# A change to a kernel

A Trainium2 kernel in raw Bass. Each change is traced through the code before it is run; then its result is given, and at the end why.

## The inputs

From the reference program:

~~~python
D_MODEL = 1024
BATCH = 1
SEQ = 512
DEPTH = 1
DEC_BATCH = 1
DEC_SEQ = 2048
PAST_LEN = 128
HEAD_DIM = 64
N_HEADS = 8
N_KV_HEADS = 2
ATTN_W = N_HEADS * HEAD_DIM
KV_W = N_KV_HEADS * HEAD_DIM
CONV_W = D_MODEL - ATTN_W
CONV_GROUPS = 8
CONV_K = 31
WINDOW = 128
BLOCK = 128
D_FF = 2816
FFN_CONV_K = 3
IN_W = ATTN_W + 2 * KV_W + 2 * CONV_W
NEG_INF = -1e30
kernel_name = "hymba_swa_conformer_convffn_encoder"
_drawn_inputs = setup_inputs
def setup_inputs(seed: int = 0) -> dict:
    key = jax.random.key(seed)
    ks = jax.random.split(key, 20)
    f32 = jnp.float32
    nrm = lambda k, shape, s: jax.random.normal(k, shape, dtype=f32) * s
    L = DEPTH
    return {
        "x_prompt": nrm(ks[0], (BATCH, SEQ, D_MODEL), 1.0),
        "x_sample": nrm(ks[1], (DEC_BATCH, DEC_SEQ, D_MODEL), 1.0),
        "norm1_g": 1.0 + nrm(ks[2], (L, D_MODEL), 0.02),
        "w_in": nrm(ks[3], (L, D_MODEL, IN_W), D_MODEL ** -0.5),
        "q_norm_g": 1.0 + nrm(ks[4], (L, HEAD_DIM), 0.02),
        "k_norm_g": 1.0 + nrm(ks[5], (L, HEAD_DIM), 0.02),
        "attn_sink": nrm(ks[6], (L, N_HEADS), 0.5),
        "conv_dw_w": nrm(ks[7], (L, CONV_K, CONV_W), CONV_K ** -0.5),
        "conv_dw_b": nrm(ks[8], (L, CONV_W), 0.02),
        "conv_ln_g": 1.0 + nrm(ks[9], (L, CONV_W), 0.02),
        "conv_ln_b": nrm(ks[10], (L, CONV_W), 0.02),
        "w_out": nrm(ks[11], (L, D_MODEL, D_MODEL), D_MODEL ** -0.5),
        "norm2_g": 1.0 + nrm(ks[12], (L, D_MODEL), 0.02),
        "ffn_w_gate": nrm(ks[13], (L, D_MODEL, D_FF), D_MODEL ** -0.5),
        "ffn_w_up": nrm(ks[14], (L, D_MODEL, D_FF), D_MODEL ** -0.5),
        "ffn_dw_w": nrm(ks[15], (L, FFN_CONV_K, D_FF), FFN_CONV_K ** -0.5),
        "ffn_dw_b": nrm(ks[16], (L, D_FF), 0.02),
        "ffn_w_down": nrm(ks[17], (L, D_FF, D_MODEL), D_FF ** -0.5),
    }
def setup_inputs(seed=0):
    import zlib
    import numpy as np
    out = dict(_drawn_inputs(seed))
    spreads = {}
    factors = {'norm1_g': 5.109,
     'q_norm_g': 8.0,
     'k_norm_g': 8.0,
     'attn_sink': 4.739,
     'conv_dw_b': 11.722,
     'conv_ln_g': 19.151,
     'conv_ln_b': 17.843,
     'norm2_g': 4.075,
     'ffn_dw_b': 5.963}
    for name, (base, spread) in spreads.items():
        noise = np.random.default_rng([zlib.crc32(name.encode()), seed]).standard_normal(out[name].shape)
        drawn = base * np.exp(spread * noise) if base else spread * noise
        out[name] = __import__('jax').numpy.asarray(drawn.astype(out[name].dtype))
    for name, factor in factors.items():
        out[name] = (out[name] * factor).astype(out[name].dtype)
    return out
~~~

## The kernel

This version passes the check below. Parts that the changes do not touch are left out, as marked.

~~~python
from contextlib import ExitStack
import numpy as np
import concourse.bass as bass
from concourse import mybir
F32 = mybir.dt.float32
F32R = mybir.dt.float32r
ALU = mybir.AluOpType
ACT = mybir.ActivationFunctionType
P = 128
D_MODEL = 1024
PROMPT, SAMPLE = 512, 2048
TOKENS = PROMPT + SAMPLE
HEADS, KV_HEADS, HEAD_DIM = 8, 2, 64
GROUP = HEADS // KV_HEADS
ATTN_W = HEADS * HEAD_DIM
KV_W = KV_HEADS * HEAD_DIM
CONV_W = D_MODEL - ATTN_W
TAPS = 31
HALO = TAPS // 2
WINDOW = 128
D_FF = 2816
FFN_TAPS = 3
KT = D_MODEL // P
CT = CONV_W // P
FT = D_FF // P
AT = ATTN_W // P
TB = 512
CHUNKS = TOKENS // TB
BLOCKS = TB // P
BAND = 3 * P
PROJ = 2 * CT + 2 + AT
NORMED = 1 + AT
F_V, F_GLU = NORMED, NORMED + 1
# ... lines 34 to 41 stand in the diff
TH = TC + 2
TQ = TP + 2
PAD_SPANS = ((0, 1), (1 + PROMPT, 1), (2 + TOKENS, PAD_COLS - TOKENS - 2))
ZERO_STORES = 4 + 2 * len(PAD_SPANS)
EDGES_AT, PADS_AT = 4, 31
# ... lines 47 to 53 stand in the diff
PROMPT_U = PROMPT + 2 * HALO
U_COLS = PROMPT_U + SAMPLE + 2 * HALO
def window_start(w):
    return TC * min(w, PLAIN) + TP * max(w - PLAIN, 0)
def needs_chunk(w):
    col = min(window_start(w + 1) + 1, TOKENS + 1)
    return 0 if col <= PROMPT + 1 else min(CHUNKS - 1, 1 + (col - PROMPT - 2) // TB)
# ... lines 61 to 71 stand in the diff
    START[_p] = len(SLOT)
    if _p[0] == "A":
# ... lines 74 to 81 stand in the diff
OUTPUT = {}
for _n, _s in enumerate(SLOT):
# ... lines 84 to 88 left out
        OUTPUT[_s] = len(OUTPUT)
OUTPUTS = list(OUTPUT)
A_OUTPUTS = OUTPUT["A", CHUNKS - 1, PROJ - 1] + 1
WEIGHT = [s[2] + (PROJ if s[0] == "O" else 0) if s[0] in "AO" else None for s in SLOT]
STORES = [s[0] in "AO" and WEIGHT.index(WEIGHT[n]) == n for n, s in enumerate(SLOT)]
# ... lines 94 to 103 stand in the diff
def kts(c, n):
# ... lines 105 to 107 left out
def band_blocks(c):
    return (1 if c in (0, 1) else 0), BLOCKS + 2 - (1 if c in (0, CHUNKS - 1) else 0)
# ... lines 110 to 119 left out
PE_SIDE = {n: [] for n in range(SLOTS + 1)}
ACT_SIDE = {n: [] for n in range(SLOTS + 1)}
DVE_SIDE = {n: [] for n in range(SLOTS + 1)}
POOL_SIDE = {n: [] for n in range(SLOTS + 1)}
# ... lines 124 to 128 left out
for _c in range(CHUNKS):
    _b = AT_SLOT["A", _c, 0]
    if _c + 1 < CHUNKS:
        for _f, _t in ((2, 0), (4, 2)):
# ... lines 133 to 137 left out
        for _p, _f in enumerate((7, 8, 10, 11)):
# ... lines 139 to 153 left out
for _c in range(CHUNKS):
# ... lines 155 to 157 left out
    for _k in range(KT):
        DVE_SIDE[_n2[_k]].append(("norm2", _c, _k))
        POOL_SIDE[_n2[_k]].append(("norm2", _c, _k))
for _c in range(CHUNKS):
# ... lines 162 to 174 left out
    for _j in range(CT):
        ACT_SIDE[_l + _at[8] + _j].append(("ln_swish", _c, _j))
        DVE_SIDE[_l + _at[8] + _j].append(("ln_low", _c, _j))
        POOL_SIDE[_l + _at[8] + _j].append(("ln_store", _c, _j))
for _N in range(BLOCKS * CHUNKS):
    _c, _n, _ks = block_of(_N)
    _b = block_slot(_N)
    if _n == 0:
        POOL_SIDE[_b - 2].append(("load_kv", _c))
        ACT_SIDE[_b - (2 if _c == 0 else 1)].append(("k_high", _c))
        DVE_SIDE[_b - (2 if _c == 0 else 1)].append(("k_low", _c))
    if _N > 0:
        POOL_SIDE[_b - 4].append(("load_q", _c, _n))
    ACT_SIDE[_b - (2 if _n else 1)].append(("attn_q_high", _N))
    DVE_SIDE[_b - (2 if _n else 1)].append(("attn_q_low", _N))
    for _t in range(GROUP):
# ... lines 191 to 193 left out
    DVE_SIDE[_b + 6].append(("denom", _N))
# ... lines 195 to 206 stand in the diff
    kind = SLOT[n][0]
    tile = {"A": 0.4, "O": 1.8, "G": 2.1, "D": 0.6}[kind]
# ... lines 209 to 212 left out
for _c in range(CHUNKS):
# ... lines 214 to 222 left out
        for _i in range(_y - _x + 1):
            CONV_OPS_AT[_x + _i] = (_at + _done[_i], _at + _done[_i + 1])
SHARED = {}
for _n in range(SLOTS):
    for _t in PE_SIDE[_n]:
        if _t[0] in ("norm1", "v_transpose", "norm2", "ln_sum", "ln_var", "values"):
# ... lines 229 to 249 left out
KH = KT // 2
ROW_PAIRS = FT // 2
GROUPS = 2 * ROW_PAIRS
PASSES = [[0]] + [[i, i + 1] for i in range(1, ROW_PAIRS, 2)]
PASS_OF = {i: n for n, p in enumerate(PASSES) for i in p}
A_OF = {1: "A11", 2: "A12", 3: "S4", 4: "A22", 5: "S1", 6: "S2", 7: "S3"}
B_OF = {1: "B11", 2: "B21", 3: "B22", 4: "T4", 5: "T1", 6: "T2", 7: "T3"}
# ... lines 257 to 264 stand in the diff
PROD = []
for _q in range(PAIRS):
    for _i in range(ROW_PAIRS):
        for _s in range(2):
            _g = 2 * _i + _s
# ... lines 270 to 278 left out
PRODS = len(PROD)
Y_PLAIN, H_PLAIN, DN_PLAIN = 2 * KT * PLAIN, FT * PLAIN, 2 * (KT - 1) * PLAIN
# ... lines 281 to 294 left out
ACT_AT = {k: [] for k in range(PRODS + 4)}
DVE_AT = {k: [] for k in range(PRODS + 4)}
for _gi in range(ALL_GROUPS):
    for _e, _p in enumerate((1, 5, 6)):
        ACT_AT[at(_gi, _p) + 1].append(("copy", _gi, _e))
    for _x, _p in enumerate((2, 3, 7)):
# ... lines 301 to 305 left out
    _b = at(_gi - 1, 2) - 2
    for _i, _s in enumerate(SUM_ORDER):
        DVE_AT[_b + _i].append(("sum", _gi, _s))
_t = -LEAD
FIRST_SPLITS = 0
for _k in range(PRODS):
    _t = max(_t, _k - (1 if PROD[_k][0] == "D" and PROD[_k][3] >= DOWN_RING else LEAD))
# ... lines 313 to 318 left out
    for _x, _p in enumerate((2, 3, 7, 4)):
        _t = at(_gi, _p) + 1
# ... lines 321 to 326 left out
    for _x, _p in enumerate((2, 3, 7, 4)):
        _t = at(_gi, _p) + 1
# ... lines 329 to 333 left out
for _k in DOWNS:
    DVE_AT[_k + 1].append(("y_add", _k))
for _gi in range(2, ALL_GROUPS):
    for _a, _k in (("A11", at(_gi - 2, 1)), ("A12", at(_gi - 2, 2)), ("A22", at(max(_gi - 3, 0), 4)), ("A21", at(_gi - 2, 7))):
# ... lines 338 to 340 left out
for _q in range(PAIRS):
    if _q > 0:
        _g = GROUPS * _q - 1
# ... lines 344 to 367 stand in the diff
def u_window(c):
# ... lines 369 to 371 left out
def out_bank(e):
    return e % 3 if e < A_OUTPUTS else (e - A_OUTPUTS + A_OUTPUTS % 3) % 4
# ... lines 374 to 378 left out
def encoder_layer(nc, x, x_tok, w_in, w_out, w_ffn, w_down, w_pass, params, consts, y):
    with ExitStack() as ctx:
# ... lines 381 to 383 left out
        k_d = dram("k_scratch", (P, TOKENS))
        v_d = dram("v_scratch", (TOKENS // P, P, KV_W))
        u_d = dram("u_scratch", (CT, P, U_COLS))
        cat_d = dram("cat_scratch", (CHUNKS, 2, P, KT, TB))
        x2_d = dram("x2_scratch", (KT, P, PAD_COLS))
        h2_d = dram("h2_scratch", (KT, P, PAD_COLS))
# ... lines 390 to 394 left out
        def sem(name):
            return ctx.enter_context(nc.semaphore(name))
        bank = [ctx.enter_context(nc.psum_tensor(f"bank{i}", [P, 512], F32)) for i in range(8)]
# ... lines 398 to 412 left out
        def run(offset, *specs):
            got = []
            for name, shape, dt in specs:
                size = 4 * int(np.prod(shape[1:]))
                assert offset + size <= place_end, (name, offset + size, place_end)
                got.append(nc.alloc_sbuf_tensor_at(name, shape, dt, offset=base0 + offset))
                offset += -(-size // 32) * 32
            return got
        WT = 4 * KT * P
# ... lines 422 to 424 left out
        R_D = 2 * WT * RING
        H = 4 * KT * TB
        R_MID = R_D + 2 * H
        def up(n):
            return -(-n // 32) * 32
        R_Y = R_MID + up(4 * FH * 2 * TC)
        R_SM = R_Y + up(4 * KT * TC)
        R_HW = R_SM + 2 * up(4 * TH) + 2 * up(4 * TC)
        R_SIDE = R_HW + 2 * up(4 * KT * TH)
# ... lines 434 to 440 stand in the diff
        hw_hi, = run(R_HW, ("hw_hi", [P, KT, TH], F32R))
# ... lines 442 to 450 left out
        qk_all, q_inv, q_root, v_raw, rs1, vb, pick, spread, q_sq0, q_sq1 = run(
            R_HW, ("qk", [P, NORMED, TB], F32),
            *[(n, [P, TB], F32) for n in ("q_inv", "q_root", "v_raw", "rs1", "vb")],
            ("pick", [P, PICK_COLS], F32), ("spread", [P, NORMED * P], F32R),
# ... lines 455 to 506 stand in the diff
            p_lo[k], = run(o, (f"part{i}_lo", [P, KH, P], F32R))
# ... lines 508 to 521 left out
        def col(name, i=0):
            return par[:, PARAM_AT[name] + i:PARAM_AT[name] + i + 1]
        s_par = sem("params_loaded")
        s_set = sem("constants_set")
        s_zst = sem("pads_stored")
# ... lines 527 to 530 left out
        s_used = sem("weight_used")
# ... lines 532 to 558 left out
        s_qst = [sem(f"qk_stored{m}") for m in range(NORMED)]
        s_vr = sem("v_copied")
        s_vt = sem("v_transposed")
        s_vst = sem("v_stored")
# ... lines 563 to 567 left out
        s_l = {k: sem(f"ln_{k}") for k in ("added", "sum", "mean", "centred", "squared", "sq_added", "var", "log",
                                           "scale", "scaled", "swish", "hi", "lo")}
        s_lst = [sem(f"ln_stored{i}") for i in range(2)]
        s_shared = sem("shared_bank_read")
        s_kv = sem("kv_loaded")
        s_ql = [sem(f"q_loaded{i}") for i in range(2)]
        s_ahq = sem("attention_input_hi_ready")
        s_alq = sem("attention_input_split")
        s_qk = sem("scores_ready")
# ... lines 577 to 589 left out
        s_ast = sem("attention_stored")
        s_cat = sem("cat_loaded")
        s_xb = [sem(f"residual_loaded{o}") for o in range(KT)]
        s_x2 = sem("x2_ready")
        s_x2q = sem("x2_squared")
# ... lines 595 to 598 left out
        s_x2st = sem("x2_stored")
        s_h2st = sem("h2_stored")
# ... lines 601 to 610 left out
        s_mlo = sem("mid_lo_ready")
        s_yl = [sem(f"y_residual_loaded{i}") for i in range(KT)]
        s_y = sem("y_ready")
        s_yst = [sem(f"y_stored{i}") for i in range(KT)]
# ... lines 615 to 627 left out
        def y_outputs(k):
            q, F, j = PROD[k][1:]
# ... lines 630 to 632 left out
        def gu_index(w, h, i):
            return FT * w + FH * h + i
# ... lines 635 to 641 stand in the diff
        @block.sync
        def _(sp):
# ... lines 644 to 688 left out
            def load_residual(c):
                sp.wait_ge(s_used, START["O", c])
                if c > 0:
                    sp.wait_ge(s_h2st, x2_stores(c - 1))
                else:
# ... lines 694 to 700 stand in the diff
                if w == 0:
                    sp.wait_ge(s_zst, 16 * ZERO_STORES)
                    for m in range(NORMED):
# ... lines 704 to 710 stand in the diff
            def load_y(w, o):
                if w > 0:
                    sp.wait_ge(s_yst[o], 16 * w)
                sp.wait_ge(s_x2st, x2_stores(needs_chunk(w)))
                sp.dma_start(yb[:, o, :], x2_d[o, :, 1 + TC * w:1 + TC * (w + 1)]).then_inc(s_yl[o], 16)
            def load_pair_window(q, b):
                w = PLAIN + 2 * q + (b in ("B12", "B22"))
# ... lines 718 to 725 stand in the diff
                else:
                    sp.wait_ge(s_used, SLOTS + at(GROUPS * q - 1, {"B11": 1, "B21": 2, "B22": 3, "B12": 7}[b]) + 1)
                sp.dma_start(b_raw[b][:], h2_d.rearrange("k p n -> p k n")[:, half:half + KH,
                                                                           window_start(w):window_start(w) + TQ]) \
                  .then_inc(s_hw[B_LOADED.index(b)], 16)
            def load_part(gi, a):
# ... lines 732 to 741 left out
                sp.dma_start(p_raw[part_key(gi, a)][:], w_ffn[2 * f + gi % 2][:, half:half + KH, :]) \
                  .then_inc(s2_w[a in ("A21", "A22")][gi % 2], 16)
# ... lines 744 to 749 stand in the diff
            def load_pair_y(q, i):
                if q > 0:
                    sp.wait_ge(s_yst[i], 16 * (PLAIN + KT * q))
# ... lines 753 to 789 left out
            for n in range(SLOTS):
# ... lines 791 to 797 left out
                if s[0] == "A" and s[1] + 1 < CHUNKS:
# ... lines 799 to 804 left out
                    if f == 2:
                        load_xt(c, 2)
# ... lines 807 to 813 stand in the diff
                    load_window(s[1] + 1, s[3] - 1)
                if s[0] == "G" and s[2] == 0 and s[4] == 1 and 1 <= s[3] < 1 + KT:
                    load_y(s[1], s[3] - 1)
                for c in range(CHUNKS):
                    if n == START["O", c] - 4:
                        load_cat(c, 1)
                    if n == START["O", c] - (6 if c else 3):
# ... lines 821 to 828 stand in the diff
            for a in ("A21", "A22", "A11", "A12"):
# ... lines 830 to 843 left out
        def _(pool):
# ... lines 845 to 858 left out
            def load_conv_window(c, pair_):
# ... lines 860 to 864 left out
                for i in range(2):
                    j = 2 * pair_ + i
                    pool.wait_ge(s_ust[j], 16 * (c + 1 if c in (0, CHUNKS - 1) else c + 2))
                    pool.dma_start(win[i][:], u_d[j, :, u_window(c):u_window(c) + TB + 2 * HALO]).then_inc(s_win[i], 16)
            def load_kv(c):
                if c > 0:
                    pool.wait_ge(s_qk, GROUP * BLOCKS * c)
                    pool.wait_ge(s_pv, BLOCKS * c)
                n0, n1 = band_blocks(c)
                t0 = BLOCKS * c - 1
                stored = c + 1 if c in (0, CHUNKS - 1) else c + 2
                pool.wait_ge(s_qst[0], 16 * stored)
                pool.wait_ge(s_vst, 16 * stored)
                if c > 0:
                    pool.dma_start(kw[:, P * n0:P * n1], k_d[:, P * (t0 + n0):P * (t0 + n1)]).then_inc(s_kv, 16)
                pool.dma_start(vw[:, n0:n1, :], v_d[t0 + n0:t0 + n1].rearrange("n p d -> p n d")).then_inc(s_kv, 16)
            def load_q(c, n):
                N = BLOCKS * c + n
                if N >= 2:
                    pool.wait_ge(s_qk, GROUP * (N - 1))
                for m in range(1, NORMED):
                    pool.wait_ge(s_qst[m], 16 * (c + 1))
# ... lines 887 to 894 left out
            def store_ln(c, j):
                hi, lo = ln_out[j % 2]
                pool.wait_ge(s_l["hi"], CT * c + j + 1)
                pool.dma_start(cat_d[c, 0, :, AT + j, :], hi[:]).then_inc(s_lst[j % 2], 16)
                pool.wait_ge(s_l["lo"], CT * c + j + 1)
# ... lines 900 to 909 stand in the diff
            store_weight(0)
            for n in range(SLOTS + 1):
# ... lines 912 to 923 left out
                            store_y(before[1], o)
                for t in POOL_SIDE[n]:
                    if t[0] == "load_window":
                        load_conv_window(*t[1:])
                    elif t[0] == "load_kv":
                        load_kv(*t[1:])
                    elif t[0] == "load_q":
                        load_q(*t[1:])
                    elif t[0] == "attn_store":
                        store_attn(*t[1:])
# ... lines 934 to 955 left out
        def _(act):
# ... lines 957 to 1048 left out
            def k_high(c):
                if c == 0:
                    act.wait_ge(s_qn, 1)
                    nc.scalar.activation(kw_hi[:, P:P + TB], qk[0], ACT.Copy).then_inc(s_ahq, 1)
                    return
                act.wait_ge(s_kv, 16 + 32 * c)
                n0, n1 = band_blocks(c)
                nc.scalar.activation(kw_hi[:, P * n0:P * n1], kw[:, P * n0:P * n1], ACT.Copy).then_inc(s_ahq, 1)
            def attn_q_high(N):
                if N == 0:
                    act.wait_ge(s_qn, NORMED)
# ... lines 1060 to 1104 left out
            def ln_squares(c, half):
                act.wait_ge(s_l["centred"], c + 1)
                if half:
                    act.wait_ge(s_l["sq_added"], (CT - 1) * c + 1)
# ... lines 1109 to 1114 stand in the diff
                act.wait_ge(s_l["var"], c + 1)
# ... lines 1116 to 1132 left out
            def x2_square(c, o):
                n = KT * c + o
                act.wait_ge(s_x2, n + 1)
                if o >= 2:
# ... lines 1137 to 1143 stand in the diff
                    act.wait_ge(s_h2, KT * c)
# ... lines 1145 to 1148 left out
            def window_high(w, p):
                act.wait_ge(s_hw[p], 16 * (w + 1))
                nc.scalar.activation(hw_hi[:, PK * p:PK * (p + 1), :], hw_raw[:, PK * p:PK * (p + 1), :], ACT.Copy) \
# ... lines 1152 to 1158 stand in the diff
                    for j in range(CT):
                        act.wait_ge(s_ust[j], 16 * CHUNKS)
# ... lines 1161 to 1166 left out
            def mid_high(w, h, i):
# ... lines 1168 to 1183 stand in the diff
                else:
# ... lines 1185 to 1190 left out
            def pair_window_high(q, b):
                if q > 0:
                    act.wait_ge(s_used, SLOTS + at(GROUPS * q - 1, {v: p for p, v in B_OF.items()}[b]) + 1)
                if b in B_LOADED:
# ... lines 1195 to 1203 stand in the diff
                x = (0, 2, 1)[e]
# ... lines 1205 to 1210 left out
            def pair_tap0(gi, x):
# ... lines 1212 to 1215 left out
                else:
                    act.wait_ge(s_used, SLOTS + at(gi, 4) + 1)
# ... lines 1218 to 1223 stand in the diff
                act.wait_ge(s_c3, H_PLAIN + 4 * hidden_pair(gi) + x + 1)
# ... lines 1225 to 1249 left out
            for n in range(SLOTS + 1):
# ... lines 1251 to 1277 left out
                for t in ACT_SIDE[n]:
# ... lines 1279 to 1310 left out
                    elif t[0] == "ln_swish":
# ... lines 1312 to 1322 stand in the diff
                for t in ACT_AT[k]:
# ... lines 1324 to 1336 left out
        def _(dve):
# ... lines 1338 to 1507 left out
            def attn_low(N):
                dve.wait_ge(s_ahi, N + 1)
                nc.vector.tensor_tensor(al[:].bitcast(F32R), bank[SHARE][:].rearrange("p (t q) -> p t q", t=AT),
                                        ah[:], ALU.subtract).then_inc(s_shared, 1)
# ... lines 1512 to 1518 stand in the diff
                dve.wait_ge(s_x2q, KT * c + o + 1)
# ... lines 1520 to 1523 left out
                else:
                    dve.wait_ge(s_n2a, n - 1)
                    nc.vector.tensor_tensor(n2_acc[:], n2_acc[:], sq[o % 2][:], ALU.add).then_inc(s_n2a, 1)
# ... lines 1527 to 1533 stand in the diff
                part = slice(PK * p, PK * (p + 1))
                nc.vector.tensor_tensor(hw_lo[:, part, :], hw_raw[:, part, :], hw_hi[:, part, :].bitcast(F32),
                                        ALU.subtract).then_inc(s_hwlo, 1)
            def gate_conv(w, h, i):
# ... lines 1538 to 1549 left out
                nc.vector.scalar_tensor_tensor(t[:], gb[J % 2][:, 2:TC + 2], col("ffn_w", FFN_TAPS * f + 2), t[:],
                                               ALU.mult, ALU.add).then_inc(s_c3, 1)
# ... lines 1552 to 1558 stand in the diff
                J = gu_index(w, h, i)
                dve.wait_ge(s_mhi, J + 1)
                nc.vector.tensor_tensor(mid[:, i, 1, :], cv[J % 2][:], mid[:, i, 0, :].bitcast(F32), ALU.subtract) \
# ... lines 1562 to 1568 stand in the diff
                    dve.wait_ge(s_yl[o], 16 * (w + 1))
                else:
                    dve.wait_ge(s_y, d_index(w, 0, o) + 1)
                nc.vector.tensor_tensor(yb[:, o, :], bank[out_bank(OUTPUT["D", w, h, o])][:, 0:TC], yb[:, o, :],
                                        ALU.add).then_inc(s_y, 1)
            def part_sum(gi, a):
                n = 4 * gi
                if gi >= 2 and a != "S3":
# ... lines 1577 to 1582 stand in the diff
                        dve.wait_ge(s2_s, n + SUM_ORDER.index(t) + 1)
# ... lines 1584 to 1677 left out
            for n in range(SLOTS + 1):
# ... lines 1679 to 1706 left out
                for t in DVE_SIDE[n]:
# ... lines 1708 to 1737 left out
                    elif t[0] == "ln_low":
# ... lines 1739 to 1749 stand in the diff
                        pair_window_low(*t[1:])
# ... lines 1751 to 1776 left out
        def _(pe):
# ... lines 1778 to 1946 left out
            def values(N):
                c, n, ks = block_of(N)
                pe.wait_ge(s_shared, SHARED["values", N] - 1)
                pe.wait_ge(s_pt, T_SEQ[N, KV_HEADS - 1, ks[-1]] + 1)
                for kt in ks:
                    for g in range(KV_HEADS):
                        rows = slice(HEAD_DIM * g, HEAD_DIM * (g + 1))
                        mm = nc.tensor.matmul(bank[SHARE][rows, :].rearrange("p (t q) -> p t q", t=GROUP),
# ... lines 1955 to 1960 left out
                nc.tensor.matmul(bank[SHARE][:], ones[:], ln_acc[:], start=True, stop=True).then_inc(s_l["sum"], 1)
# ... lines 1962 to 2074 left out
    bias = np.where(dist <= WINDOW, -dist, np.float32(NEG))
# ... lines 2076 to 2133 left out
~~~

## The check

Each version is built for the chip and then run in the instruction-level simulator with its race detector on. The run must end, and the outputs must be finite and agree with the reference within bounds. A version can fail by a data race, a semaphore race, a deadlock, NaN or inf, wrong values, a read of memory that it has not written, or a refusal by the build. The simulator fills memory that was never written with NaN and refuses most reads of bytes that still belong to an earlier tile.

## Change 1, to the kernel above

~~~diff
--- before.py
+++ after.py
@@ -34,8 +34,8 @@
 NORM_ROWS = NORMED * KV_HEADS
 PIECES = 4
 PK = KT // PIECES
-PLAIN, PAIRS = 4, 1
-TP = 406
+PLAIN, PAIRS = 2, 2
+TP = 416
 TC = 2 * -(-(TOKENS + 1 - 2 * PAIRS * TP) // (2 * PLAIN))
 OUT_COLS = TC * PLAIN + 2 * TP * PAIRS
 PAD_COLS = OUT_COLS + 2
@@ -47,7 +47,6 @@
 FH = FT // 2
 GU_TILES = 2 * FH
 D_TILES = KT * FH // KT
-HALF = GU_TILES + D_TILES
 RING = 4
 AHEAD = 2
 NEG = -1e30
@@ -61,11 +60,8 @@
 A_HEAD = F_GLU
 PHASES = [("A", c, 0, PROJ) for c in range(CHUNKS - 1)]
 PHASES += [("A", CHUNKS - 1, 0, A_HEAD), ("O", 0), ("A", CHUNKS - 1, A_HEAD, PROJ)]
-for _w in range(PLAIN):
-    PHASES.append(("F", _w, 0))
-    if _w + 1 < CHUNKS:
-        PHASES.append(("O", _w + 1))
-    PHASES.append(("F", _w, 1))
+PHASES += [("G", 0, 0), ("D", 0, 0), ("O", 1), ("G", 0, 1), ("D", 0, 1), ("O", 2)]
+PHASES += [("G", 1, 0), ("D", 1, 0), ("O", 3), ("G", 1, 1), ("O", 4), ("D", 1, 1)]
 SLOT = []
 START = {}
 for _p in PHASES:
@@ -74,8 +70,9 @@
         SLOT += [("A", _p[1], f) for f in range(_p[2], _p[3])]
     elif _p[0] == "O":
         SLOT += [("O", _p[1], o) for o in range(KT)]
+    elif _p[0] == "G":
+        SLOT += [("G", _p[1], _p[2], i // 2, i % 2) for i in range(GU_TILES)]
     else:
-        SLOT += [("G", _p[1], _p[2], i // 2, i % 2) for i in range(GU_TILES)]
         SLOT += [("D", _p[1], _p[2], i) for i in range(D_TILES)]
 SLOTS = len(SLOT)
 AT_SLOT = {s: n for n, s in enumerate(SLOT)}
@@ -94,10 +91,10 @@
 SPLIT = [s[0] not in "AO" or STORES[n] for n, s in enumerate(SLOT)]
 SPLITS = [sum(SPLIT[:n + 1]) for n in range(SLOTS)]
 STORED = [sum(STORES[n % RING:n + 1:RING]) for n in range(SLOTS)]
-ATTN_AT = {0: (16, 10), 1: (59, 10), 2: (103, 20), 3: (178, 20), 4: (252, 20)}
-CONV_AT = {0: (12, 47), 1: (58, 96), 2: (108, 165), 3: (181, 240), 4: (256, 312)}
+ATTN_AT = {0: (16, 10), 1: (57, 10), 2: (99, 10), 3: (139, 10), 4: (177, 9)}
+CONV_AT = {0: (12, 47), 1: (58, 89), 2: (100, 130), 3: (141, 170), 4: (181, 207)}
 LN_SUM = {c: 1 if c == 1 else 0 for c in CONV_AT}
-LN_STEPS = {c: tuple(LN_SUM[c] + i for i in ((1, 1, 2, 2, 3, 3, 4, 4, 5) if c < 2 else (1, 2, 3, 4, 5, 6, 7, 8, 9)))
+LN_STEPS = {c: tuple(LN_SUM[c] + i for i in (1, 1, 2, 2, 3, 3, 4, 4, 5))
             for c in CONV_AT}
 LN_AT = {c: CONV_AT[c][1] + 1 for c in CONV_AT}
 PAIR_OPS = 2 * TAPS
@@ -195,12 +192,12 @@
     for _g in range(KV_HEADS):
         ACT_SIDE[_b + 6 + _g].append(("normalise", _N, _g))
     for _i, (_g, _k) in enumerate((g, k) for g in range(KV_HEADS) for k in _ks):
-        PE_SIDE[_b + 7 + _i // 2].append(("transpose", _N, _g, _k))
-        ACT_SIDE[_b + 8 + _i // 2].append(("copy_t", _N, _g, _k))
-    PE_SIDE[_b + 10].append(("values", _N))
-    ACT_SIDE[_b + 11].append(("attn_high", _N))
-    DVE_SIDE[_b + 11].append(("attn_low", _N))
-    POOL_SIDE[_b + 11].append(("attn_store", _c, _n))
+        PE_SIDE[_b + 7 + _i // 3].append(("transpose", _N, _g, _k))
+        ACT_SIDE[_b + 8 + _i // 3].append(("copy_t", _N, _g, _k))
+    PE_SIDE[_b + 9].append(("values", _N))
+    ACT_SIDE[_b + 10].append(("attn_high", _N))
+    DVE_SIDE[_b + 10].append(("attn_low", _N))
+    POOL_SIDE[_b + 10].append(("attn_store", _c, _n))
 WORK = {"norm_h": 2.0, "h_low": 1.6, "qk_norm": 1.0, "qk_inverse": 2.3, "qk_low": 0.9, "bias": 2.0, "denom": 0.4, "k_low": 1.4, "attn_q_low": 1.0, "attn_low": 0.9,
         "ln_add": 2.6, "ln_centre": 3.1, "ln_add2": 1.3, "ln_apply": 3.1, "ln_low": 0.8, "norm2": 1.0}
 def conv_room(n):
@@ -257,8 +254,10 @@
 B_ORDER = ["B11", "T1", "T2", "B21", "B22", "T3", "T4"]
 SUM_ORDER = ["S1", "S2", "S3", "S4"]
 SUMS_READ = {"A11": 3, "S1": 2, "S2": 4, "A12": 4, "S4": 4, "S3": 3, "A22": 1}
+WINDOW_STEPS = [(-7, "sum T1"), (-6, "low B11"), (-6, "sum T2"), (-5, "low T1"), (-5, "sum T3"), (-4, "sum T4"),
+                (-3, "low T2"), (-3, "low B21"), (-2, "low B22"), (-1, "low T3"), (0, "low T4")]
 B_LOADED = ["B11", "B12", "B21", "B22"]
-HI_RING, DOWN_RING = 5, 4
+HI_RING, DOWN_RING = 4, 4
 LEAD = 3
 def down_parts(F):
     return 4 * len(PASSES[F])
@@ -344,24 +343,25 @@
         for _b, _p in (("B11", 1), ("B21", 2), ("B22", 3), ("B12", 7)):
             SP_AT[at(_g, _p) + 1].append(("window", _q, _b))
         _n = at(GROUPS * _q, 1)
-        for _i, _t in enumerate(("T1", "T2", "T3", "T4")):
-            DVE_AT[_n - 6 + _i].append(("window_sum", _q, _t))
         for _i, _b in enumerate(B_ORDER):
-            ACT_AT[_n - 6 + _i].append(("window_high", _q, _b))
-            DVE_AT[_n - 6 + _i].append(("window_low", _q, _b))
+            ACT_AT[_n - 7 + _i].append(("window_high", _q, _b))
+        for _i, _w in WINDOW_STEPS:
+            DVE_AT[_n + _i].append(("window_sum" if _w[:3] == "sum" else "window_low", _q, _w[4:]))
     else:
-        for _i, _b in enumerate(B_ORDER[5:]):
+        for _i, _b in enumerate(B_ORDER[4:]):
             ACT_AT[_i].append(("window_high", _q, _b))
             DVE_AT[_i + 1].append(("window_low", _q, _b))
     for _w in range(2):
         SP_AT[at(GROUPS * _q, 2)].append(("y", _q, _w))
-LAST = START["F", PLAIN - 1, 1]
-PAIR_LOADS = {LAST + 10 + i: b for i, b in enumerate(("B11", "B12", "B22", "B21"))}
-PAIR_DVE = {LAST + 17 + i: t for i, t in enumerate((
-    ("window_sum", 0, "T1"), ("window_low", 0, "B11"), ("window_sum", 0, "T2"), ("window_low", 0, "T1"),
-    ("window_sum", 0, "T3"), ("window_sum", 0, "T4"), ("window_low", 0, "T2"), ("window_low", 0, "B21"),
-    ("window_low", 0, "B22"), ("sum", 0, "S1"), ("sum", 0, "S2"), ("sum", 0, "S3"), ("sum", 0, "S4")))}
-PAIR_ACT = {LAST + 17 + i: ("window_high", 0, b) for i, b in zip((0, 2, 3, 4, 5), B_ORDER)}
+LAST = START["G", PLAIN - 1, 1]
+LAST_O = START["O", CHUNKS - 1]
+PAIR_LOADS = {LAST_O + 2: ["B12"], LAST_O + 3: ["B22"], LAST_O + KT - 1: ["B11", "B21"]}
+PAIR_DVE = {LAST_O + KT + i: t for i, t in (
+    (1, [("sum", 0, "S1"), ("sum", 0, "S2"), ("sum", 0, "S3"), ("sum", 0, "S4")]),
+    (2, [("window_sum", 0, "T1")]), (3, [("window_sum", 0, "T2"), ("window_low", 0, "B11")]),
+    (4, [("window_sum", 0, "T3")]), (5, [("window_sum", 0, "T4")]),
+    (6, [("window_low", 0, "T1")]), (7, [("window_low", 0, "T2")]), (9, [("window_low", 0, "B21")]))}
+PAIR_ACT = {LAST_O + KT + i: b for i, b in ((3, "B11"), (4, "T1"), (6, "T2"), (8, "B21"))}
 assert max(PAIR_DVE) < SLOTS - 1
 def padded(c):
     return 1 + TB * c + (1 if TB * c >= PROMPT else 0)
@@ -434,7 +434,9 @@
         R_X = R_Y - H
         cat_hi, cat_lo = run(R_D, ("cat_hi", [P, KT, TB], F32R), ("cat_lo", [P, KT, TB], F32R))
         mid, = run(R_MID, ("mid", [P, FH, 2, TC], F32R))
-        x2, = run(R_X, ("x2", [P, KT, TB], F32))
+        x2_first, = run(R_X, ("x2", [P, KT, TB], F32))
+        x2_last, = run(R_SIDE - H, ("x2_last", [P, KT, TB], F32))
+        x2 = [x2_first] * (CHUNKS - 1) + [x2_last]
         yb, = run(R_Y, ("yb", [P, KT, TC], F32))
         gb = run(R_SM, ("gb0", [P, TH], F32), ("gb1", [P, TH], F32))
         cv = run(R_SM + 2 * up(4 * TH), ("cv0", [P, TC], F32), ("cv1", [P, TC], F32))
@@ -455,52 +457,52 @@
             ("q_sq0", [P, TB], F32), ("q_sq1", [P, TB], F32))
         q_parts, q_hi = run(R_HW + 4 * TB * NORMED, ("q_parts", [P, TB], F32R), ("q_hi", [P, TB], F32R))
         qk = [qk_all[:, m, :] for m in range(NORMED)]
-        s0, s1, q0, q1, kw, vw, bias, win0, win1, cc, ln_acc, ln_st, ln_a, ln_b, zeros, ah, al, qt_hi, kw_hi = run(
-            R_SIDE, ("S0", [P, GROUP, BAND], F32), ("S1", [P, GROUP, BAND], F32),
+        ln_acc, ln_st, ln_a, ln_b = run(R_SIDE, *[(n, [P, TB], F32) for n in ("ln_acc", "ln_st", "ln_a", "ln_b")])
+        zeros, = run(R_SIDE + 3 * 4 * TB, ("zeros", [P, CT * HALO], F32))
+        R_ATTN = R_SIDE + 4 * 4 * TB
+        s0, s1, q0, q1, kw, vw, bias, win0, win1, cc, ah, al, qt_hi, kw_hi = run(
+            R_ATTN, ("S0", [P, GROUP, BAND], F32), ("S1", [P, GROUP, BAND], F32),
             ("qt0", [P, AT, P], F32), ("qt1", [P, AT, P], F32), ("kw", [P, TB + 2 * P], F32),
             ("vw", [P, BLOCKS + 2, KV_W], F32), ("bias", [P, BAND], F32), ("win0", [P, TB + 2 * HALO], F32),
-            ("win1", [P, TB + 2 * HALO], F32), ("cc", [P, CT, TB], F32), ("ln_acc", [P, TB], F32), ("ln_st", [P, TB], F32),
-            ("ln_a", [P, TB], F32), ("ln_b", [P, TB], F32), ("zeros", [P, CT * HALO], F32),
+            ("win1", [P, TB + 2 * HALO], F32), ("cc", [P, CT, TB], F32),
             ("attn_hi", [P, AT, P], F32), ("attn_lo", [P, AT, P], F32), ("qt_hi", [P, AT, P], F32R),
             ("kw_hi", [P, TB + 2 * P], F32R))
         q_sq = [q_sq0, q_sq1, *sig, ub[0]]
-        Q_AT = R_SIDE + 2 * 4 * GROUP * BAND
+        Q_AT = R_ATTN + 2 * 4 * GROUP * BAND
         *qt_lo, kw_lo = run(Q_AT, ("qt0_lo", [P, AT, P], F32R), ("qt1_lo", [P, AT, P], F32R), ("kw_lo", [P, TB + 2 * P], F32R))
         S, qt, win = [s0, s1], [q0, q1], [win0, win1]
         sq, n2_acc, n2_rs = [ln_a, ln_b], ln_acc, ln_st
         ln_out = [(ln_a, ln_b), (ln_acc, ln_st)]
-        spread_raw, = run(R_SIDE + 2 * 4 * GROUP * BAND + 2 * 4 * AT * P, ("spread_raw", [P, NORMED * P], F32))
+        spread_raw, = run(R_ATTN + 2 * 4 * GROUP * BAND + 2 * 4 * AT * P, ("spread_raw", [P, NORMED * P], F32))
         x0, = run(R_X, ("x0", [P, KT, TB], F32))
-        x0_sq1, x0_acc, rs0 = run(R_SIDE, ("x0_sq1", [P, PK, TB], F32), ("x0_acc", [P, PK, TB], F32), ("rs0", [P, TB], F32))
+        x0_sq1, x0_acc, rs0 = run(R_ATTN, ("x0_sq1", [P, PK, TB], F32), ("x0_acc", [P, PK, TB], F32), ("rs0", [P, TB], F32))
         x0_sq = [x0_acc, x0_sq1, cc[:, 0:PK, :], cc[:, PK:2 * PK, :]]
         B_BYTES, E_BYTES, V_BYTES, W_BYTES, Y_BYTES = up(4 * KH * TQ), up(4 * TQ), up(4 * TP), 4 * KH * P, up(4 * KT * TP)
         M_BYTES = up(4 * 4 * 2 * 2 * TP)
-        b_at = [R_D + B_BYTES * i for i in range(4)] + [R_SIDE + B_BYTES * i for i in range(8)]
+        LATE = R_SIDE - H
+        ring_end = B_BYTES + 11 * W_BYTES
+        late_end, side_end = LATE + 3 * B_BYTES, R_ATTN + 6 * B_BYTES
+        lo_at = dict(zip(B_ORDER, [R_D + B_BYTES * i for i in range(4)] + [R_ATTN + B_BYTES * i for i in range(3)]))
+        hi_at = dict(B11=R_ATTN + 3 * B_BYTES, T1=R_ATTN + 4 * B_BYTES, T2=R_ATTN + 5 * B_BYTES, B21=LATE, B22=0,
+                     T3=LATE + B_BYTES, T4=LATE + 2 * B_BYTES)
         e_at = [R_D + 4 * B_BYTES + E_BYTES * i for i in range(3)]
-        w_at = [R_HW + W_BYTES * i for i in range(13)] + [W_BYTES * i for i in range(5 + HI_RING)] +             [R_SIDE + 8 * B_BYTES + V_BYTES]
-        w_end = W_BYTES * (5 + HI_RING)
-        b_at.append(w_end)
-        v_at = [w_end + B_BYTES + V_BYTES * i for i in range(3)] + [R_SIDE + 8 * B_BYTES]
-        m_at = R_MID
-        y_at = [R_MID + M_BYTES + Y_BYTES * i for i in range(2)]
-        b_at.append(R_HW - B_BYTES)
-        assert R_D + 4 * B_BYTES + 3 * E_BYTES <= R_MID and R_HW + 13 * W_BYTES <= R_SIDE
-        assert v_at[2] + V_BYTES <= R_D and R_SM <= b_at[13] and y_at[1] + Y_BYTES <= b_at[13]
+        m_at = e_at[2] + E_BYTES
+        y_at = [m_at + M_BYTES + Y_BYTES * i for i in range(2)]
+        w_hi_at = [R_SM + W_BYTES * i for i in range(HI_RING)]
+        w_first = [R_SM + W_BYTES * (HI_RING + i) for i in range(5)] + [side_end, side_end + W_BYTES]
+        w_rest = [B_BYTES + W_BYTES * i for i in range(11)] + [late_end]
+        v_at = [ring_end, late_end + W_BYTES, side_end + 2 * W_BYTES, y_at[1] + Y_BYTES]
+        assert ring_end + V_BYTES <= R_D and w_first[4] + W_BYTES <= LATE and R_SM + HI_RING * W_BYTES >= R_HW
+        assert v_at[1] + V_BYTES <= R_ATTN and v_at[3] + V_BYTES <= R_SM
         b_raw, b_lo, b_hi = {}, {}, {}
-        for i, b in enumerate(B_ORDER):
-            lo_at, hi_at = b_at[i], b_at[7 + i]
-            b_raw[b], = run(lo_at, (f"{b}_raw", [P, KH, TQ], F32))
-            b_lo[b], = run(lo_at, (f"{b}_lo", [P, KH, TQ], F32R))
-            b_hi[b], = run(hi_at, (f"{b}_hi", [P, KH, TQ], F32R))
+        for b in B_ORDER:
+            b_raw[b], = run(lo_at[b], (f"{b}_raw", [P, KH, TQ], F32))
+            b_lo[b], = run(lo_at[b], (f"{b}_lo", [P, KH, TQ], F32R))
+            b_hi[b], = run(hi_at[b], (f"{b}_hi", [P, KH, TQ], F32R))
         b_raw["B12"] = b_raw["T3"]
-        w_place = {("A", 0, a): i for i, a in enumerate(("A11", "S1", "S2", "A12", "S4", "S3"))}
-        w_place["A22", 0] = 6
-        w_hi_at = w_at[7:7 + HI_RING]
-        w_rest = w_at[7 + HI_RING:]
-        w_places = [("A", 1, a) for a in ("A11", "S1", "S2", "A12", "S4", "S3")] + [("A22", 1), ("A22", 2)] + \
-            [("D", i) for i in range(DOWN_RING)]
-        w_offset = {k: w_at[i] for k, i in w_place.items()}
-        w_offset.update({k: w_rest[i] for i, k in enumerate(w_places)})
+        w_offset = dict(zip([("A", 0, a) for a in ("A11", "S1", "A12", "S3")] + [("A22", 0), ("A", 0, "S2"), ("A", 0, "S4")], w_first))
+        w_offset.update(zip([("A", 1, a) for a in ("A11", "S1", "S2", "A12", "S4", "S3")] + [("A22", 1), ("A22", 2)] +
+                            [("D", i) for i in range(DOWN_RING)], w_rest))
         p_raw, p_lo = {}, {}
         for i, (k, o) in enumerate(w_offset.items()):
             p_raw[k], = run(o, (f"part{i}_raw", [P, KH, P], F32))
@@ -635,7 +637,7 @@
         def d_index(w, h, o):
             return KT * (2 * w + h) + o
         def d_tile(w, h, o):
-            return START["F", w, h] + GU_TILES + (o * FH + FH - 1) // KT
+            return START["D", w, h] + (o * FH + FH - 1) // KT
         def x2_stores(c):
             return 16 * KT * (c + 1)
         X_FROM = (R_X - R_MID) // (2 * 4 * TC)
@@ -694,7 +696,7 @@
                     sp.wait_ge(s_hlo, PIECES * CHUNKS)
                     sp.wait_ge(s_tsq, BLOCKS * (CHUNKS - 1))
                 for o in range(KT):
-                    sp.dma_start(x2[:, o, :], x[:, o, TB * c:TB * (c + 1)]).then_inc(s_xb[o], 16)
+                    sp.dma_start(x2[c][:, o, :], x[:, o, TB * c:TB * (c + 1)]).then_inc(s_xb[o], 16)
             def load_window(w, p):
                 c = needs_chunk(w)
                 sp.wait_ge(s_h2st, x2_stores(c))
@@ -704,7 +706,7 @@
                         sp.wait_ge(s_qst[m], 16 * CHUNKS)
                     sp.wait_ge(s_vst, 16 * CHUNKS)
                 else:
-                    sp.wait_ge(s_used, START["F", w - 1, 1] + GU_TILES)
+                    sp.wait_ge(s_used, START["G", w - 1, 1] + GU_TILES)
                 sp.dma_start(hw_raw[:, PK * p:PK * (p + 1), :],
                              h2_d.rearrange("k p n -> p k n")[:, PK * p:PK * (p + 1), TC * w:TC * w + TH]) \
                   .then_inc(s_hw[p], 16)
@@ -718,8 +720,8 @@
                 half = KH * (b in ("B21", "B22"))
                 sp.wait_ge(s_h2st, x2_stores(needs_chunk(w)))
                 if q == 0:
-                    sp.wait_ge(s_used, START["O", CHUNKS - 1] + KT)
-                    sp.wait_ge(s_h2st, x2_stores(CHUNKS - 1))
+                    if b in ("B11", "B21"):
+                        sp.wait_ge(s_used, START["O", CHUNKS - 1] + KT)
                     sp.wait_ge(s_ast, 32 * BLOCKS * CHUNKS)
                     for i in range(2):
                         sp.wait_ge(s_lst[i], 16 * CT * CHUNKS)
@@ -744,6 +746,7 @@
             def load_down(d):
                 if d < DOWN_RING:
                     sp.wait_ge(s_used, SLOTS)
+                    sp.wait_ge(s_h2st, x2_stores(CHUNKS - 1))
                 else:
                     sp.wait_ge(s_used, SLOTS + DOWNS[d - DOWN_RING] + 1)
                 sp.dma_start(p_raw["D", d % DOWN_RING][:], w_pass[d % (len(DOWNS) // PAIRS)]).then_inc(s_rw[d % DOWN_RING], 16)
@@ -807,7 +810,7 @@
                         load_xt(c, 3)
                     if f in (8, 9):
                         load_xs(c, f - 6)
-                if n == START["F", 0, 0] - 4:
+                if n == START["G", 0, 0] - 4:
                     for p in range(PIECES):
                         load_window(0, p)
                 if s[0] == "D" and s[2] == 1 and s[1] + 1 < PLAIN and 1 <= s[3] < 1 + PIECES:
@@ -821,8 +824,8 @@
                         load_cat(c, 0)
                     if n + 1 == START["O", c]:
                         load_residual(c)
-                if n in PAIR_LOADS:
-                    load_pair_window(0, PAIR_LOADS[n])
+                for b in PAIR_LOADS.get(n, ()):
+                    load_pair_window(0, b)
                 if n == LAST + GU_TILES:
                     for a in ("A21", "A22", "A11", "A12"):
                         load_part(0, a)
@@ -900,10 +903,10 @@
                 pool.dma_start(cat_d[c, 1, :, AT + j, :], lo[:]).then_inc(s_lst[j % 2], 16)
             def store_x2(c, o):
                 pool.wait_ge(s_x2, KT * c + o + 1)
-                pool.dma_start(x2_d[o, :, padded(c):padded(c) + TB], x2[:, o, :]).then_inc(s_x2st, 16)
+                pool.dma_start(x2_d[o, :, padded(c):padded(c) + TB], x2[c][:, o, :]).then_inc(s_x2st, 16)
             def store_h2(c, k):
                 pool.wait_ge(s_h2, KT * c + k + 1)
-                pool.dma_start(h2_d[k, :, padded(c):padded(c) + TB], x2[:, k, :]).then_inc(s_h2st, 16)
+                pool.dma_start(h2_d[k, :, padded(c):padded(c) + TB], x2[c][:, k, :]).then_inc(s_h2st, 16)
             def store_y(w, o):
                 pool.wait_ge(s_y, d_index(w, 1, o) + 1)
                 pool.dma_start(y[o, :, TC * w:TC * (w + 1)], yb[:, o, :]).then_inc(s_yst[o], 16)
@@ -1109,6 +1112,8 @@
                 elif c > 0:
                     for i in range(2):
                         act.wait_ge(s_lst[i], 16 * CT * c)
+                else:
+                    act.wait_ge(s_zst, 16 * ZERO_STORES)
                 for i, t in enumerate((ln_a, ln_b)):
                     nc.scalar.activation(t[:], cc[:, 2 * half + i, :], ACT.Square).then_inc(s_l["squared"], 1)
             def ln_scale(c):
@@ -1137,7 +1142,7 @@
                     act.wait_ge(s_n2a, (KT - 1) * c + max(o - 2, 1))
                 elif c > 0:
                     act.wait_ge(s_n2a, (KT - 1) * c)
-                nc.scalar.activation(sq[o % 2][:], x2[:, o, :], ACT.Square).then_inc(s_x2q, 1)
+                nc.scalar.activation(sq[o % 2][:], x2[c][:, o, :], ACT.Square).then_inc(s_x2q, 1)
             def norm2_scale(c):
                 act.wait_ge(s_n2m, c + 1)
                 if c > 0:
@@ -1152,7 +1157,7 @@
                   .then_inc(s_hwhi, 1)
             def gate_copy(w, h, i):
                 J = gu_index(w, h, i)
-                act.wait_ge(s_used, START["F", w, h] + 2 * i + 1)
+                act.wait_ge(s_used, START["G", w, h] + 2 * i + 1)
                 if J >= 2:
                     act.wait_ge(s_c3, J - 1)
                 elif J == 0:
@@ -1168,16 +1173,16 @@
                 J = gu_index(w, h, i)
                 act.wait_ge(s_m, J + 1)
                 if i == 0 and (w, h) != (0, 0):
-                    act.wait_ge(s_used, START["F", w - (h == 0), 1 - h] + HALF)
+                    act.wait_ge(s_used, START["D", w - (h == 0), 1 - h] + D_TILES)
                 if i == X_FROM:
-                    c = 0 if (w, h) == (0, 0) else w + 1 if h == 1 else CHUNKS
-                    if c < CHUNKS:
-                        act.wait_ge(s_h2st, x2_stores(c))
+                    act.wait_ge(s_h2st, x2_stores(2 * w + h))
                 nc.scalar.activation(mid[:, i, 0, :], cv[J % 2][:], ACT.Copy).then_inc(s_mhi, 1)
             def part_high(k):
                 t = PROD[k]
                 if k >= HI_RING:
                     act.wait_ge(s_used, SLOTS + k - HI_RING + 1)
+                else:
+                    act.wait_ge(s_mlo, H_PLAIN)
                 if t[0] == "D":
                     d = DOWN_AT[k]
                     act.wait_ge(s_rw[d % DOWN_RING], 16 * (TILES_IN[d % DOWN_RING] + d // DOWN_RING + 1))
@@ -1195,9 +1200,10 @@
                     act.wait_ge(s_hw[B_LOADED.index(b)], 16 * (PLAIN + q + 1))
                 else:
                     act.wait_ge(s2_t, 4 * q + int(b[1]))
-                if q == 0 and b in ("T3", "T4"):
+                if q == 0 and b == "B22":
                     act.wait_ge(s_used, SLOTS)
-                    act.wait_ge(s_mlo, H_PLAIN)
+                elif q == 0 and b in ("B21", "T3", "T4"):
+                    act.wait_ge(s_h2st, x2_stores(CHUNKS - 1))
                 nc.scalar.activation(b_hi[b][:], b_raw[b][:], ACT.Copy).then_inc(s_hwhi, 1)
             def copy_product(gi, e):
                 act.wait_ge(s_used, SLOTS + at(gi, (1, 5, 6)[e]) + 1)
@@ -1218,6 +1224,8 @@
                     src = output_bank(gi, 3)
                 if u > 0:
                     act.wait_ge(s_mlo, H_PLAIN + 4 * (u - 1) + x + 1)
+                elif x == 3:
+                    act.wait_ge(s_yst[KT - 1], 16 * PLAIN)
                 nc.scalar.activation(v_buf[x][:], src[:, 0:TP], ACT.Copy,
                                      scale=col("ffn_w", FFN_TAPS * hidden_tile(gi, x))).then_inc(s_c1, 1)
             def pair_swish(gi, x):
@@ -1312,11 +1320,11 @@
                         ln_swish(t[1], t[2])
                     elif t[0] == "norm2":
                         norm2_scale(t[1])
-                if n == START["F", 0, 0] - 2:
+                if n == START["G", 0, 0] - 2:
                     for p in range(PIECES):
                         window_high(0, p)
                 if n in PAIR_ACT:
-                    pair_window_high(*PAIR_ACT[n][1:])
+                    pair_window_high(0, PAIR_ACT[n])
             for k in range(FIRST_SPLITS):
                 part_high(k)
             for k in range(PRODS + 4):
@@ -1512,7 +1520,7 @@
             def residual(c, o):
                 dve.wait_ge(s_used, START["O", c] + o + 1)
                 dve.wait_ge(s_xb[o], 16 * (c + 1))
-                nc.vector.tensor_tensor(x2[:, o, :], bank[out_bank(OUTPUT["O", c, o])][:], x2[:, o, :], ALU.add) \
+                nc.vector.tensor_tensor(x2[c][:, o, :], bank[out_bank(OUTPUT["O", c, o])][:], x2[c][:, o, :], ALU.add) \
                   .then_inc(s_x2, 1)
             def norm2_add(c, o):
                 n = (KT - 1) * c + o
@@ -1527,7 +1535,7 @@
             def norm2_apply(c, k):
                 dve.wait_ge(s_n2s, c + 1)
                 dve.wait_ge(s_x2st, x2_stores(c))
-                nc.vector.scalar_tensor_tensor(x2[:, k, :], x2[:, k, :], col("g2", k), n2_rs[:],
+                nc.vector.scalar_tensor_tensor(x2[c][:, k, :], x2[c][:, k, :], col("g2", k), n2_rs[:],
                                                ALU.mult, ALU.mult).then_inc(s_h2, 1)
             def window_low(w, p):
                 dve.wait_ge(s_hwhi, PIECES * w + p + 1)
@@ -1552,7 +1560,7 @@
             def mid_product(w, h, i):
                 J = gu_index(w, h, i)
                 dve.wait_ge(s_sl, J + 1)
-                dve.wait_ge(s_used, START["F", w, h] + 2 * i + 2)
+                dve.wait_ge(s_used, START["G", w, h] + 2 * i + 2)
                 nc.vector.tensor_tensor(cv[J % 2][:], bank[out_bank(OUTPUT["G", w, h, i, 1])][:, 0:TC], cv[J % 2][:],
                                         ALU.mult).then_inc(s_m, 1)
             def mid_low(w, h, i):
@@ -1562,7 +1570,7 @@
                   .then_inc(s_mlo, 1)
             def y_add(w, h, o):
                 if o == KT - 1:
-                    dve.wait_ge(s_used, START["F", w, h] + HALF)
+                    dve.wait_ge(s_used, START["D", w, h] + D_TILES)
                 else:
                     dve.wait_ge(s_dn, (KT - 1) * (2 * w + h) + o + 1)
                 if h == 0:
@@ -1577,6 +1585,8 @@
                     dve.wait_ge(s_used, SLOTS + at(gi - 2, {"S1": 5, "S2": 6, "S4": 3}[a]) + 1)
                 elif gi == 1 and a == "S1":
                     dve.wait_ge(s_used, SLOTS)
+                elif gi == 0 and a == "S1":
+                    dve.wait_ge(s_ast, 32 * BLOCKS * CHUNKS)
                 two = {"S1": ("A21", "A22"), "S2": ("S1", "A11"), "S3": ("A21", "A11"), "S4": ("A12", "S2")}[a]
                 for t in two:
                     if t in SUM_ORDER:
@@ -1739,11 +1749,10 @@
                         ln_low(t[1], t[2])
                     elif t[0] == "norm2":
                         norm2_apply(t[1], t[2])
-                if n == START["F", 0, 0] - 2:
+                if n == START["G", 0, 0] - 2:
                     for p in range(PIECES):
                         window_low(0, p)
-                if n in PAIR_DVE:
-                    t = PAIR_DVE[n]
+                for t in PAIR_DVE.get(n, ()):
                     if t[0] == "window_sum":
                         pair_window_sum(*t[1:])
                     elif t[0] == "window_low":
~~~

### Trace

1. The diff in order.
 - Geometry: `PLAIN, PAIRS = 2, 2`, `TP = 416`; `HALF` goes.
 - `PHASES` splits F into G and D, and O4 now lies between G(1,1) and D(1,1).
 - `ATTN_AT`, `CONV_AT` and `LN_STEPS` are retimed.
 - Transposes are packed three to a slot; values move to `_b + 9` and the attention outputs to `_b + 10`.
 - `HI_RING` becomes 4. `WINDOW_STEPS`, `PAIR_LOADS`, `PAIR_DVE` and `PAIR_ACT` are retimed.
 - `x2` becomes a list, with `x2_last` at `R_SIDE - H`.
 - The LN scratch is split off before `R_ATTN`; `zeros` aliases `ln_b`; the pair-phase buffers are re-placed.
 - Waits change in `load_pair_window`, `load_down`, `ln_squares`, `mid_high`, `part_high`, `pair_window_high`, `pair_tap0` and `part_sum`.

2. Geometry.
 - TC = 2*ceil((2561-1664)/4) = 450, TH = 452, TQ = 418, PAD_COLS = 2566.
 - `needs_chunk` gives 0, 1, 2, 3, 4, 4 for w = 0..5; for example w = 3 has col 1733, so 1 + 1219//512 = 3.
 - Every width is even and at most 512.

3. Slots, with PROJ = 14, GU_TILES = 22 and D_TILES = 11.
 - A0-A3 0-55, A4 head 56-61, O0 62-69, A4 tail 70-77.
 - G00 78, D00 100, O1 111, G01 119, D01 141, O2 152.
 - G10 160, D10 182, O3 193, G11 201, O4 223, D11 231, SLOTS = 242.
 - `max(PAIR_DVE)` is 223 + 8 + 9 = 240, under 241, so the assert holds.

4. Could `x2` be overwritten by `mid`? R_X is 88768 and X_FROM = 23232//3600 = 6. `mid_high` waits for `x2_stores(2 * w + h)`: chunks 0, 1, 2, 3 before G00, G01, G10, G11, matching the O that precedes each. O4 uses `x2_last` at 139392-155776, over hw_hi's tail and hw_raw. `load_residual(4)` waits `s_used >= 223`, by which time G(1,1) has been consumed. Both are closed.

5. Pair buffers, B_BYTES = 6688.
 - Raw B12 and B22 load at slots 225 and 226 into R_ATTN 0-13376 (S0, S1, part of qt). `s_ast` at its full count covers the attention readers.
 - B11 and B21 land on `cat_hi`/`cat_lo` and keep `s_used >= START["O", CHUNKS - 1] + KT`.
 - The hi halves of B21, T3 and T4 cover x2_last, ln_acc and ln_st; all three wait for `x2_stores(CHUNKS - 1)`.
 - B22's hi half at 0 waits for SLOTS.
 - v_at[3] is 117856-119520, inside yb row 7 (117752-119552); `act.wait_ge(s_yst[KT - 1], 16 * PLAIN)` guards it.
 - `load_part`'s waits are left out.

6. `zeros` shares the place of `ln_b`. Its readers are the pad stores, and the first write of `ln_b` is `ln_squares(0, ...)`. The new `act.wait_ge(s_zst, 16 * ZERO_STORES)` sits there in the c == 0 arm for the first half, so this closes.

7. Space: R_SIDE = 155776 and R_ATTN = 163968. The attention run takes 45824, ending at 209792; v_at[2] ends at 204096 + 4096 + 1664 = 209856. The old layout ended at 153312 + 52224 + 1632 + 2048 = 209216. Growth is 640 bytes. `place_end` is not printed, so the total cannot be compared with the limit.

8. Attention timing. `block_slot` is left out. The pair in `ATTN_AT` reads as start and step: old chunk 3 gives 178 + 3*20 = 238, just before its conv end 240, and new chunk 2 gives 99 + 30 = 129, just before 130. Blocks are then:
 - chunk 0: 16, 26, 36, 46
 - chunk 1: 57, 67, 77, 87
 - chunk 2: 99, 109, 119, 129
 - chunk 3: 139, 149, 159, 169
 - chunk 4: 177, 186, 195, 204

 The distance from a chunk's last block to the next chunk's first is 11, 12, 10, 8. Before the change it was 13, 14, 15, 14. Does the chunk handover still fit in 8?

9. Handover lines. `load_kv(c)` is on the Pool list at `_b - 2` and holds `pool.wait_ge(s_qk, GROUP * BLOCKS * c)` and `pool.wait_ge(s_pv, BLOCKS * c)`. `k_high(c)` is on ACT's list at `_b - 1` for c > 0 and waits `act.wait_ge(s_kv, 16 + 32 * c)`. `values(N)` is on PE's list at `_b + 9` and waits for `s_pt` of the block's last copy. `copy_t` is on ACT's list at `_b + 8 + _i // 3`.
 - 0 to 1: block 3 at 46 has copies in 54 and 55 and values at 55. load_kv(1) is at 55 and k_high(1) at 56. The copies precede k_high on ACT.
 - 2 to 3: block 11 at 129 has copies in 137 and 138 (six items) and values at 138. load_kv(3) is at Pool 137 and k_high(3) at ACT 138. In ACT's list for 138 the N = 11 copies were appended before N = 12's k_high, so values(11) can run and release Pool. This fits with nothing to spare.

10. Handover 3 to 4. Block 15 is at 169. Its normalises are ACT 175 and 176, its transposes PE 176 and 177, its copies ACT 177 and 178, and its values PE 178. load_kv(4) is Pool 175, and k_high(4) is ACT 176.
 - ACT reaches k_high(4) in slot 176 and waits for s_kv >= 16 + 128 = 144. With one transfer for chunk 0 and two for each later chunk, that is 16 + 4*32, so both of chunk 4's transfers must have landed.
 - Pool cannot issue them: it waits for s_pv >= 16. Taking one increment per `values(N)` (the increment line is left out, but the count per chunk is BLOCKS), the 16th is values(15).
 - PE's values(15) waits for s_pt of block 15's last copy.
 - That copy is an ACT instruction of slot 177 or later, behind k_high(4) on ACT's own queue. The Trainium skill's PSUM page says the ScalarE queue is strict FIFO, so it cannot overtake the wait.

 The cycle is ACT k_high(4), Pool load_kv(4), PE values(15), ACT copy_t(15), and back to ACT k_high(4).

11. Could another arm avoid it? `k_high` returns early only for c == 0, and `load_kv` skips the s_pv wait only for c == 0. Every list is indexed by the same slot n, so engine speeds do not matter. DVE's k_low(4) is also at slot 176, which adds no way out. The cycle depends on `block_slot` following `ATTN_AT`.

12. Remaining places. The chunk 4 block at 204 stores at 214, and ln_store ends at 208 + 5 + 3 = 216, before load_cat at 217 and 219. O1, O2 and O3 have more room. Earlier buffers show no printed-line race.

13. Forecast: the 177 start leaves eight slots where the chain needs ten, and ACT waits in slot 176 for a load that its own later copies must release. This is certain on every schedule if the slots are as read. The unprinted space limit and the unseen `load_part` waits are only possible faults. A deadlock around slot 176 is expected first.

Verdict before the run: it deadlocks (chance of passing: 10 in 100).

### Result

The version deadlocked.

~~~text
DeadlockException: Deadlock detected!
simulate(): machine quiescent with 16 timeline(s) still parked — deadlock:
  Core 0: ACT waits for PL, PL waits for PE, PE waits for ACT.
  Core 0: ACT is stuck at I-4172 (Activation, kernel.py:1059): kv_loaded (Sem179) is 112 and must be >= 144. PL I-2091 (DMACopy, kernel.py:882) would add 16, but comes 1 instruction after I-2090, where PL is stuck; 1 more instruction would add to it.
  Core 0: PL is stuck at I-2090 (EventSemaphore, just before kernel.py:882): attention_ready (Sem196) is 15 and must be >= 16. PE I-20616 (Matmult, kernel.py:1963) would add 1, but comes 51 instructions after I-20560, where PE is stuck; 4 more instructions would add 
~~~

## Trying a fix

Step 10 found it: ACT needs kv_loaded 144 but has 112; PL needs attention_ready 16, has 15; PE waits for ACT; the text is cut at PE. `4: (177, 9)` sets it off. Starting chunk 4 at 179 restores handover 2 to 3's ten slots; other handovers have that.

~~~diff
--- before.py
+++ after.py
@@ -92,5 +92,5 @@
 SPLITS = [sum(SPLIT[:n + 1]) for n in range(SLOTS)]
 STORED = [sum(STORES[n % RING:n + 1:RING]) for n in range(SLOTS)]
-ATTN_AT = {0: (16, 10), 1: (57, 10), 2: (99, 10), 3: (139, 10), 4: (177, 9)}
+ATTN_AT = {0: (16, 10), 1: (57, 10), 2: (99, 10), 3: (139, 10), 4: (179, 9)}
 CONV_AT = {0: (12, 47), 1: (58, 89), 2: (100, 130), 3: (141, 170), 4: (181, 207)}
 LN_SUM = {c: 1 if c == 1 else 0 for c in CONV_AT}
~~~

Block 15's copies at 177 and 178 now precede `k_high(4)` at 178, so values(15) can release Pool. Blocks fall at 179, 188, 197 and 206; the last stores at 216, before load_cat at 217. The last block sits one slot before the conv end, as in chunks 2 and 3. No buffer moves and no count changes. Left-out `load_part` waits, the shared-bank order around norm2 and a later race hidden by the deadlock remain the risks. Chance of passing: 82 in 100.

The patched version passed the check.

The run confirms that a start at 179 clears the deadlock in the simulator; the patched version was not run on a chip. The patch cures the fault: ACT's copies now stand before the wait that they release. It gives up two slots of chunk 4's earlier start and keeps the rest of the change. The block slots rest on the left-out `block_slot`, which the passing run fits. Handover 2 to 3 also has no slot to spare.

## Why change 1 failed

The rule is in-order issue: the Trainium skill's PSUM page calls the ScalarE queue strict FIFO, so an activation behind a blocked wait cannot run to release it. A chip would hang too.

In the earlier kernel the handovers were 13 to 15 slots apart and a block's copies ended at `_b + 10`, so the next chunk's `k_high` always came after them on ACT.

The trace in hindsight. Steps 8 to 10 decided it, and they hold: the gap of eight, `k_high(4)` in slot 176, and copies in 177 and 178.

Step 8 inferred `block_slot` from old timings, and step 10 took one `s_pv` increment per block; both results fit. Step 10 names `values(15)` as the place where PE waits. The message has PE stopped 51 instructions before the matmul that would add to the count, which is more than `values(15)` holds, so PE was already waiting for ACT ahead of it. Which wait held it there is cut from the message. PE's later wait in `values(15)` needs the same copies, so the cycle of step 10 stands. Step 13's ten slots proved enough; nine was not run.

The space limit left open in step 7 is settled: the version built. The patched version keeps the buffers and waits of steps 4 to 6, so its pass settles those for the simulator only. The `load_part` waits were left out.

To carry over. When a static slot schedule is tightened, check at every handover that no in-order queue has the wait for a reload ahead of an instruction that the release of the buffer needs, directly or through other engines. Where the offsets within a block are alike, the smallest gap decides. A wait that counts two transfers, as `k_high` does, also waits for the release of both their buffers.
